# A change to a kernel

A Trainium2 kernel in raw Bass. Each change is traced through the code before it is run; then its result is given, and at the end why.

## The inputs

From the reference program:

~~~python
D_MODEL = 1024
BATCH = 1
SEQ = 512
DEPTH = 2
MLA_HEADS = 8
MLA_Q_LORA = 256
MLA_KV_LORA = 128
MLA_NOPE = 64
MLA_ROPE = 32
MLA_V = 64
MLA_WIDTH = MLA_HEADS * MLA_V
DIFF_HEADS = 4
DIFF_HEAD_DIM = 64
DIFF_WIDTH = DIFF_HEADS * 2 * DIFF_HEAD_DIM
DIFF_ROT = DIFF_HEAD_DIM // 4
ROPE_THETA = 500000.0
Q_BLOCK = 128
DEEPNORM_ALPHA = (2 * DEPTH) ** 0.25
DEEPNORM_BETA = (8 * DEPTH) ** -0.25
LN_EPS = 1e-5
RMS_EPS = 1e-6
IN_SPLITS = (MLA_Q_LORA, MLA_KV_LORA, MLA_ROPE, MLA_WIDTH,
             DIFF_WIDTH, DIFF_WIDTH, DIFF_WIDTH, DIFF_WIDTH, 2 * D_MODEL)
IN_COLS = sum(IN_SPLITS)
SSM_WIDTH = 512
SSM_GROUP = 16
SSM_GROUPS = SSM_WIDTH // SSM_GROUP
SSM_STATE = 64
LOG_DT_MIN = math.log(1e-3)
LOG_DT_MAX = math.log(1e-1)
ATTN_HEADS = 8
HEAD_DIM = 64
ATTN_WIDTH = ATTN_HEADS * HEAD_DIM
D_FF = 2816
FFN_RES = 0.5
N_SUB = 3
IN_WIDTH = SSM_WIDTH + 3 * ATTN_WIDTH + ATTN_HEADS + 2 * D_MODEL
_drawn_inputs = setup_inputs
def setup_inputs(seed=0):
    out = dict(first_inputs(seed))
    for name, value in second_inputs(seed + 1).items():
        if name != "x":
            out[name + "_2"] = value
    return out
def setup_inputs(seed=0):
    import zlib
    import numpy as np
    out = dict(_drawn_inputs(seed))
    spreads = {}
    factors = {'g_q': 8.0,
     'w_q_up': 3.417,
     'g_kv': 8.0,
     'w_kv_up': 3.075,
     'diff_lambda': 2.829,
     'g_diff': 8.0,
     'w_branch_a': 3.06,
     'b_merge': 8.0,
     'mod_b_2': 2.9,
     'norm_pre_2': 4.306,
     'norm_post_2': 5.621,
     'ssm_a_re_2': 200.0,
     'ssm_a_im_2': 65.64,
     'ssm_log_dt_2': 80.832,
     'ssm_b_re_2': 118.52,
     'ssm_b_im_2': 114.736,
     'ssm_c_re_2': 126.632,
     'ssm_c_im_2': 125.856}
    for name, (base, spread) in spreads.items():
        noise = np.random.default_rng([zlib.crc32(name.encode()), seed]).standard_normal(out[name].shape)
        drawn = base * np.exp(spread * noise) if base else spread * noise
        out[name] = __import__('jax').numpy.asarray(drawn.astype(out[name].dtype))
    for name, factor in factors.items():
        out[name] = (out[name] * factor).astype(out[name].dtype)
    return out
~~~

## The kernel

This version passes the check below. Parts that the changes do not touch are left out, as marked.

~~~python
import math
import numpy as np
import concourse.bass as bass
from concourse import mybir
from contextlib import ExitStack
F32 = mybir.dt.float32
F32R = mybir.dt.float32r
ALU = mybir.AluOpType
ACT = mybir.ActivationFunctionType
AX = mybir.AxisListType
P = 128
D = 1024
T = 512
DEPTH = 2
KT = D // P
TT = T // P
HA, QL, KVL, NOPE, ROPE, VH = 8, 256, 128, 64, 32, 64
# ... lines 18 to 35 left out
SW, SG, SN, SP_ = 512, 16, 16, 64
NG = SW // SG
HF = 8
FF = 2816
FT = FF // P
# ... lines 41 to 43 left out
NSUB = 3
# ... lines 45 to 47 left out
class Count:
    def __init__(self, sem):
        self.sem, self.n = sem, 0
    def mark(self, ins):
        ins.then_inc(self.sem, 1)
        self.n = self.n + 1
    def done(self, eng, ins):
        self.mark(ins)
        eng.wait_ge(self.sem, self.n)
# ... lines 57 to 82 left out
        self.hi = [mem(f"w_hi{s}", [P, BLK], F32R) for s in range(RING)]
# ... lines 84 to 86 left out
        self.hi_done, self.lo_done, self.used = sem("w_hi_done"), sem("w_lo_done"), sem("w_used")
# ... lines 88 to 105 left out
    nc.tensor.matmul(out, wl, xh, start=start, stop=False)
    nc.tensor.matmul(out, wh, xl, start=False, stop=False)
    return nc.tensor.matmul(out, wh, xh, start=False, stop=stop)
# ... lines 109 to 111 left out
def values(nc, pe, ring, b0, xh, xl, out, after=None):
# ... lines 113 to 132 left out
        last = nc.tensor.matmul(out[:, t * P:(t + 1) * P], r[:, t:t + 1].broadcast_to([P, P]), ident, start=True, stop=True)
    return last
def first_block(nc, mem, consts, ring, bank, xT, xh, xl, l, w_in, g_q, w_q_up, g_kv, w_kv_up,
                diff_lambda, g_diff, w_branch_a, w_branch_b, b_merge, w_out, ln_gamma, ln_beta,
                lam_dram, c, mod_w, mod_cols):
    ident, rot_a, rot_d, rope_dram, ones, eps = consts
    ctx = ExitStack()
    sems = []
    def sem(name):
        sems.append(ctx.enter_context(nc.semaphore(name)))
        return sems[-1]
    V_GQ, V_GKV, V_GD, V_BM, V_LG, V_LB, V_C, NV = 0, 2, 3, 4, 20, 28, 36, 44
# ... lines 145 to 160 left out
    VA = mem("VA", [P, TT, AW], F32)
    VD = mem("VD", [P, TT, DW], F32)
    QD = mem("QD", [P, HD, T], F32)
    KD = mem("KD", [P, HD, T], F32)
    SG = mem("SG", [P, 2 * TT, T], F32)
# ... lines 166 to 168 left out
    sq = mem("sq", [P, 3, T], F32, over="PTr1")
# ... lines 170 to 194 left out
    acc = mem("acc", [P, T], F32, over="PTr0")
# ... lines 196 to 198 left out
    evac = [sem(f"evacuated{b}") for b in range(8)]
# ... lines 200 to 209 left out
    s_root, s_spread = sem("root_ready"), sem("root_spread")
    s_ctanh, s_mused, s_mturn = sem("c_tanh"), sem("mod_used"), sem("mod_turned")
    s_mload = [sem(f"mod_load{i}") for i in range(len(mraw))]
    s_dve, s_act = sem("dve_step"), sem("act_step")
# ... lines 214 to 249 left out
    before = [max((d for d in range(i) if slot_of[d] == slot_of[i]), default=-1) for i in range(NCH)]
    load_at, at = [], 0
    for i in range(NCH):
# ... lines 253 to 255 left out
        at = max(at, first if before[i] < 0 else chunk_at[before[i]] + 9)
# ... lines 257 to 260 left out
    used, turn = [0] * 8, {}
    def hold(label, b):
        turn[label] = (b, used[b])
        used[b] += 1
# ... lines 265 to 270 left out
    for label, b in (("sum_lat", 4), ("rkr", 6), ("root_q", 5), ("root_kv", 7)):
# ... lines 272 to 315 left out
    for i, label in enumerate(order):
# ... lines 317 to 322 left out
    for i, label in enumerate(order):
# ... lines 324 to 326 left out
    for label, b in ((("mod", NGR - 5), 4), (("mod", NGR - 4), 5), (("out", 4), 6), (("mod", NGR - 3), 7), (("out", 5), 4),
                     (("mod", NGR - 2), 5), (("out", 6), 6), (("out", 7), 7), (("mod", NGR - 1), 4), ("mean", 5), ("var", 6)):
        hold(label, b)
    def free(pe, label):
        b, k = turn[label]
        if k:
            pe.wait_ge(evac[b], k)
        return bank[b]
    def held(label):
        return bank[turn[label][0]]
    def read(ins, label):
        return ins.then_inc(evac[turn[label][0]], 1)
    def wait_read(eng, label):
        b, k = turn[label]
        eng.wait_ge(evac[b], k + 1)
# ... lines 342 to 406 left out
    def _(pe):
# ... lines 408 to 410 left out
        def product(out, n, s, kt, x, x_lo, wait=None, m=P):
            wh, wl = weights(n, s)
            for k in range(kt):
                if wait is not None:
                    pe.wait_ge(wait, k + 1)
                c = slice(k * P, k * P + m)
                last = mm3(nc, out, wh[:, c], wl[:, c], x[:, k, :], x_lo[:, k, :], k == 0, k == kt - 1)
            return last
# ... lines 419 to 437 left out
        def swap(i, src, rot, rows=slice(0, P)):
# ... lines 439 to 522 left out
        def attend_a(h, k):
# ... lines 524 to 528 left out
            ins = nc.tensor.matmul(out[r, :], VA[:, k, h * VH:(h + 1) * VH], PTr[h % 2][:, k, :],
# ... lines 530 to 550 left out
        def attend_d(h, k):
# ... lines 552 to 555 left out
            ins = nc.tensor.matmul(out[:, :], VD[:, k, h * P:(h + 1) * P], PTr[h % 2][:, k, :],
# ... lines 557 to 620 left out
        for i, label in enumerate(("mean", "var")):
# ... lines 622 to 631 left out
    def _(act):
        def hi(n):
            if n < B_END:
                split_hi(nc, act, ring, n, n // 4, n % 4, width(n))
        def copy(dst, label, src, scale=1.0):
# ... lines 637 to 653 left out
        for q, dst, b0, scale in (("qd", QD, B_QD, DH ** -0.5), ("kd", KD, B_KD, 1.0)):
# ... lines 655 to 703 left out
        def exp_d(j):
            for m in range(2):
                act.wait_ge(s_nm, NA + 2 * j + m + 1)
                act.wait_ge(s_tr, NA + max(j - 1, 0))
                read(nc.scalar.activation(PX[2 * (j % 2) + m][:, :], held(("sd", j, m))[:, :], ACT.Exp,
                                          bias=nmax[:, 1, 2 * j + m:2 * j + m + 1],
# ... lines 710 to 717 left out
        def gate(n):
# ... lines 719 to 722 left out
            if kind in ("g1", "g2"):
# ... lines 724 to 728 left out
                read(nc.scalar.activation((G2 if kind == "g2" else G1)[m][:, :], held((kind, m))[:, :], ACT.Tanh, scale=0.5,
                                          bias=half_b[:, i:i + 1]), (kind, m))
# ... lines 731 to 758 left out
    def _(dve):
        step = Count(s_dve)
        V = nc.vector
# ... lines 762 to 810 left out
        for i, label in enumerate(("root_q", "root_q", "root_kv")):
            wait_read(dve, ("lat", i))
            dve.wait_ge(s_spread, i // 2 + 1)
            ins = V.scalar_tensor_tensor(cT[:, i, :], cT[:, i, :], vcol[:, V_GQ + i:V_GQ + i + 1],
# ... lines 815 to 831 left out
        def chunk(i):
# ... lines 833 to 835 left out
            for k in range(2):
                w = mraw[slot][:, k * 512:(k + 1) * 512]
                cc = cs[:, 2 * (i % 4) + k:2 * (i % 4) + k + 1]
                if i % 4 == k == 0:
                    ins = V.tensor_scalar(macc[:, :], w, cc, None, ALU.mult)
                else:
                    ins = V.scalar_tensor_tensor(macc[:, :], w, cc, macc[:, :], ALU.mult, ALU.add)
# ... lines 843 to 904 left out
        def taken(n):
            kind, m = filler(n)
            if kind == "gb":
                gated(4 + m)
            if kind == "ba":
                dve.wait_ge(ring.used, n + 1)
                wait_read(dve, ("g1", m))
                label = (kind, m)
                read(V.scalar_tensor_tensor(G1[m][:, :], G1[m][:, :], 1.0, held(label)[:, :], ALU.add, ALU.mult), label)
                wait_read(dve, label)
            if kind == "bb":
                dve.wait_ge(ring.used, n + 1)
                wait_read(dve, ("g2", m))
                label = (kind, m)
                a, b = G1[m], G2[m]
                read(V.scalar_tensor_tensor(b[:, :], b[:, :], 1.0, held(label)[:, :], ALU.add, ALU.mult), label)
                wait_read(dve, label)
                step.done(dve, V.tensor_tensor(a[:, :], a[:, :], b[:, :], ALU.add))
                step.done(dve, V.tensor_scalar(MH[m][:, :], a[:, :], 0.5, None, ALU.mult))
                V.scalar_tensor_tensor(ML[m][:, :], a[:, :], 0.5, MH[m][:, :].bitcast(F32), ALU.mult, ALU.subtract).then_inc(s_m, 1)
                dve.wait_ge(s_m, m + 1)
# ... lines 926 to 988 left out
        at = {}
        def scaled(m):
            step.mark(V.tensor_tensor(xT[:, m, :], xT[:, m, :], lstd[:, :], ALU.mult))
            at[m] = step.n
# ... lines 993 to 1001 left out
    first, last = min(x.num for x in sems), max(x.num for x in sems)
# ... lines 1003 to 1015 left out
def second_block(nc, mem, consts, ring, bank, xT, xh, xl, l, mod_b, norm_pre,
                 norm_post, ffn_w_in, ffn_w_out, mix_w_in, forget_b, a_re, a_im, log_dt, b_re, b_im,
                 c_re, c_im, ssm_d, glu_w, attn_w_out, mix_w_out, mod_cols):
    ident, mask, ones, eps, u_dram, y_dram = consts
    ctx = ExitStack()
    sems = []
    def sem(name):
# ... lines 1023 to 1029 left out
    modc = mem("modc", [P, NSUB, 3, KT], F32)
    pre_s = mem("pre_s", [P, NSUB, KT], F32)
    post_s = mem("post_s", [P, NSUB, KT], F32)
    prow = mem("prow", [P, P], F32)
    pcol = mem("pcol", [P, 3, GP], F32)
    ldt = mem("ldt", [P, 2], F32)
    Br, Bi = mem("Br", [P, GP, SG], F32), mem("Bi", [P, GP, SG], F32)
    fw = mem("fw", [P, KT, HF], F32)
# ... lines 1038 to 1044 stand in the diff
    ident_r, mask_r = mem("ident_r", [P, P], F32R, over="vrow2"), mem("mask_r", [P, P], F32R, over="prow")
    pick = mem("pick", [HF, HF], F32R)
    big = mem.at
# ... lines 1048 to 1053 stand in the diff
    Cr, Ci = mem("Cr", [P, GP, 9, SG], F32), mem("Ci", [P, GP, 9, SG], F32)
    Btr, Bti = mem("Btr", [P, GP, P], F32), mem("Bti", [P, GP, P], F32)
    Mt = mem("Mt", [P, NG, P], F32)
    T1r, T1i = mem("T1r", [P, GP, P], F32), mem("T1i", [P, GP, P], F32)
# ... lines 1058 to 1063 left out
    mem.at = big
# ... lines 1065 to 1082 left out
    VT = mem("VT", [P, TT, SW], F32, over="Cr")
    PTr = [mem(f"PT2{i}", [P, TT, T], F32, over="Btr", skip=i * 16 * T) for i in range(2)]
    OA = mem("OA", [P, 4, T], F32, over="Cr", skip=16 * T)
    oh, ol = mem("oh", [P, 4, T], F32R, over="Btr"), mem("ol", [P, 4, T], F32R, over="Bti")
    MH, ML = mem("MH2", [P, KT, T], F32R, over="QT2"), mem("ML2", [P, KT, T], F32R, over="Cr")
    fl = [mem(f"fl{i}", [HF, T], F32, over="acc2", skip=i * 4 * T) for i in range(2)]
    cum = fl[1]
    cum_h, cum_l = mem("cum_h", [HF, T], F32R, over="fl0"), mem("cum_l", [HF, T], F32R, over="fl1")
    nmax, rsum, rinv = (mem(x, [P, 32], F32, over="PWr", skip=128 * i) for i, x in enumerate(("nm2", "rs2", "ri2")))
# ... lines 1092 to 1103 stand in the diff
        turn[label] = (b, used[b])
        used[b] += 1
    def hold_loop(label, banks, times):
        turn[label] = {b: used[b] for b in banks}
        for b in banks:
# ... lines 1109 to 1118 stand in the diff
    for q in ("u", "k", "q"):
        for t in range(4):
            hold((q, t), t)
# ... lines 1122 to 1136 left out
        hold(("t", j), 3 + j % 2)
        if j % TT == 0:
            hold(("o", j // TT), 5 + j // TT % 2)
# ... lines 1140 to 1150 stand in the diff
            pe.wait_ge(evac[b], k)
        return bank[b]
    def held(label):
        return bank[turn[label][0]]
    def read(ins, label):
        return ins.then_inc(evac[turn[label][0]], 1)
# ... lines 1157 to 1162 stand in the diff
    B_K, B_Q, B_V, B_MG = B_U + 4, B_U + 8, B_U + 12, B_U + 16
    B_MO = B_MG + 32
    B_END = B_OF[1] + 32
    assert B_MO + 8 == B_IN[1]
    CUT = [0, 6, 12, 17, 22]
# ... lines 1168 to 1179 left out
    def _(sp):
        sp.dma_start(prow[0:GP, :], a_re[bass.ds(l, 1)].rearrange("a (g h) p -> (a g) (h p)", h=2)).then_inc(s["params_in"], 16)
        sp.dma_start(prow[GP:2 * GP, :], a_im[bass.ds(l, 1)].rearrange("a (g h) p -> (a g) (h p)", h=2)).then_inc(s["params_in"], 16)
        sp.dma_start(ldt[2 * GP:3 * GP, :], log_dt[bass.ds(l, 1)].rearrange("a (g h) -> (a g) h", h=2)).then_inc(s["params_in"], 16)
        for dst, ap in ((Br, b_re), (Bi, b_im)):
            sp.dma_start(dst[:, :, :], ap[bass.ds(l, 1)].rearrange("a (g h) p n -> (h p) (a g) n", h=2)).then_inc(s["params_in"], 16)
        with nc.allow_non_contiguous_dma(reason="eight columns and eight numbers"):
            sp.dma_start(fw[:, :, :], mix[:, :, M_F:M_F + HF]).then_inc(s["params_in"], 16)
            sp.dma_start(fb[:, :], forget_b[bass.ds(l, 1)].rearrange("a h -> h a")).then_inc(s["params_in"], 16)
        sp.dma_start(dmat[:, :, :].rearrange("n g m -> n (g m)"), ssm_d[bass.ds(l, 1)].broadcast_to([SG, SW])).then_inc(s["params_in"], 16)
        def ffn(sub):
            def hidden(i):
# ... lines 1192 to 1237 left out
    def _(pe):
# ... lines 1239 to 1241 left out
        def product(out, n, b, kt, x, x_lo, wait=None, off=0, k0=0, total=None, at=0):
            wh, wl = weights(n, b)
            total = total or kt
            for k in range(kt):
                if wait is not None:
                    pe.wait_ge(wait, at + k0 + k + 1)
                cc = slice(off + k * P, off + k * P + P)
                last = mm3(nc, out, wh[:, cc], wl[:, cc], x[:, k0 + k, :], x_lo[:, k0 + k, :],
                           k0 + k == 0, k0 + k == total - 1)
            return last
        def products(labels, n0, x, x_lo, at, banks=None):
            banks = banks or [free(pe, label) for label in labels]
            for k in range(KT):
                pe.wait_ge(s["h_split"], at + k + 1)
                for b in range(4):
                    wh, wl = weights(n0 + b, b) if k == 0 else (ring.hi[b], ring.lo[b])
                    cc = slice(k * P, k * P + P)
# ... lines 1259 to 1278 stand in the diff
                    n = i * 4 + (B_IN[sub] + b)
                    product(bank[b], n, b, KT, xh, xl).then_inc(ring.used, 1)
            for b in range(4):
                if turn[f"in{sub}"][b]:
                    pe.wait_ge(evac[b], turn[f"in{sub}"][b])
# ... lines 1284 to 1299 stand in the diff
        products([("u", t) for t in range(4)], B_U, xh, xl, 8)
        pe.wait_ge(s["c_rows"], 64)
        for i, label in enumerate(("crow_r", "crow_i")):
            out = free(pe, label)
            for t in range(4):
                last = nc.tensor.transpose(out[:, t * P:(t + 1) * P], crow[:, i, t, :, :].rearrange("p d c -> p (d c)"), ident[:, :])
            last.then_inc(s["c_turned"], 1)
        for q, b0 in (("k", B_K), ("q", B_Q)):
            for t in range(4):
                product(free(pe, (q, t)), b0 + t, t, KT, xh, xl).then_inc(ring.used, 1)
# ... lines 1310 to 1314 left out
        for i in range(8):
            src = (T1r, T1i)[i // 4]
# ... lines 1317 to 1336 left out
        for part, label in ((Btr, "xr"), (Bti, "xi")):
# ... lines 1338 to 1370 left out
        def attend(h, k):
# ... lines 1372 to 1376 left out
            ins = nc.tensor.matmul(out[r, k * P:T], VT[:, k, h * 64:(h + 1) * 64], PTr[h % 2][:, k, k * P:T],
                                   start=k == 0, stop=k == TT - 1)
            if k == TT - 1:
                ins.then_inc(s["attended"], 1)
        for j in range(3):
            scores(j)
        for j in range(NI):
            if j + 3 < NI:
                scores(j + 3)
            pe.wait_ge(s["probs"], j + 1)
# ... lines 1387 to 1389 left out
            last.then_inc(s["turned"], 1)
# ... lines 1391 to 1394 left out
        with nc.tensor.Fori(0, KT) as i:
            base = turn["merge"]
            for b, (x, x_lo, kt, ready) in enumerate(((xh, xl, KT, None), (xh, xl, KT, None), (zh, zl, 4, "z_split"), (oh, ol, 4, "o_split"))):
                n = i * 4 + (B_MG + b)
                out = b if b < 3 else 4
                pe.wait_ge(evac[out], i + base[out])
                if ready:
                    pe.wait_ge(s[ready], 4)
                last = product(bank[out], n, b, kt, x, x_lo)
                if b == 2:
                    pe.wait_ge(evac[3], i + base[3])
                    last = product(bank[3], n, b, kt, x, x_lo, off=512)
# ... lines 1407 to 1413 stand in the diff
        def hi(n, i=None, step=0):
            if n >= B_END:
                return
            b = n % 4
            if i is None:
                split_hi(nc, act, ring, n, loads(n, b), b, BLK)
# ... lines 1420 to 1441 stand in the diff
            e = 4 * sub
            b_in, b_of, tin, tout = B_IN[sub], B_OF[sub], turn[f"in{sub}"], turn[f"out{sub}"]
            def gates(i):
                for v in range(2):
                    act.wait_ge(ring.used, i * 4 + (b_in + 2 * v + 1))
                    if not isinstance(i, int):
                        act.wait_ge(s["hidden"], i * 2 + FT * sub)
                    nc.scalar.activation(th[v][:, :], bank[2 * v], ACT.Tanh, scale=0.5).then_inc(s["tanh"], 1)
                    for n in (b_in + 4 + 2 * v, b_in + 5 + 2 * v):
                        if isinstance(i, int):
                            hi(n)
                        else:
                            hi(n, i, 4)
# ... lines 1455 to 1473 stand in the diff
        S = small
        act.wait_ge(s["r_ready"], 1)
        nc.scalar.activation(S["tx"][:, :], S["r"][:, :], ACT.Tanh, scale=0.5).then_inc(s["tanh_r"], 1)
        act.wait_ge(s["x_ready"], 1)
        nc.scalar.activation(S["tx"][:, :], S["x"][:, :], ACT.Tanh, scale=0.5).then_inc(s["tanh_x"], 1)
        act.wait_ge(s["angle_ready"], 1)
        nc.scalar.activation(S["s1"][:, :], S["yr"][:, :], ACT.Sin).then_inc(s["sines"], 1)
        nc.scalar.activation(S["sh"][:, :], S["yr"][:, :], ACT.Sin, scale=0.5).then_inc(s["sines"], 1)
# ... lines 1482 to 1488 left out
        for q, dst, b0, scale in (("k", KTr, B_K, 1.0), ("q", QT, B_Q, 64 ** -0.5)):
# ... lines 1490 to 1496 left out
        act.wait_ge(s["params_in"], 16 * 8)
        nc.scalar.activation(fl[0][:, :], held("f")[0:HF, :], ACT.Abs, bias=fb[:, :]).then_inc(s["f_abs"], 1)
        act.wait_ge(s["f_abs"], 1)
        nc.scalar.activation(fl[0][:, :], fl[0][:, :], ACT.Exp, scale=-1.0).then_inc(s["f_abs"], 1)
        act.wait_ge(s["f_abs"], 2)
        nc.scalar.activation(fl[0][:, :], fl[0][:, :], ACT.Ln, bias=ones[0:HF, 3, 0:1]).then_inc(s["f_log"], 1)
# ... lines 1503 to 1549 left out
        def keep_head(h):
            r = slice(h % 2 * 64, h % 2 * 64 + 64)
            act.wait_ge(s["attended"], h + 1)
# ... lines 1553 to 1555 left out
        for j in range(NI):
# ... lines 1557 to 1560 left out
            if q == 0 and h >= 2:
                act.wait_ge(s["attended"], h - 1)
            act.wait_ge(s["turned"], j + 1)
# ... lines 1564 to 1569 left out
        def merge(i):
            for v, b in enumerate((0, 1, 3)):
                act.wait_ge(ring.used, i * 4 + (B_MG + min(b, 2) + 1))
                if not (isinstance(i, int) and i == 0):
                    act.wait_ge(s["merged"], i)
                nc.scalar.activation(PX[v][:, :], bank[b], ACT.Tanh, scale=0.5).then_inc(evac[b], 1)
                for n in ((B_MG + 4 + v,) if v < 2 else (B_MG + 6, B_MG + 7)):
                    if isinstance(i, int):
                        hi(n + 4 * i)
                    else:
                        hi(n, i, 4)
        merge(0)
        with nc.scalar.Fori(1, KT - 1) as i:
            merge(i)
# ... lines 1584 to 1594 stand in the diff
        step = Count(s["dve_step"])
        V, S = nc.vector, small
        def tt(out, a, b, op):
            step.done(dve, V.tensor_tensor(out, a, b, op))
        def ts(out, a, x, op0, y=None, op1=None):
            ins = V.tensor_scalar(out, a, x, None, op0) if op1 is None else V.tensor_scalar(out, a, x, y, op0, op1)
            step.done(dve, ins)
        def stt(out, a, x, b, op0, op1):
            step.done(dve, V.scalar_tensor_tensor(out, a, x, b, op0, op1))
        MUL, ADD, SUB = ALU.mult, ALU.add, ALU.subtract
# ... lines 1605 to 1612 left out
        read(V.tensor_copy(vcol[:, 0:NV], held("vec")[:, 0:NV]), "vec")
        wait_read(dve, "vec")
        flat = modc[:, :, :, :].rearrange("p i j k -> p (i j k)")
        V.tensor_tensor(flat[:, None, :], mod_cols[:, bass.ds(l, 1), :], vcol[:, None, 0:MODC // P], ADD).then_inc(s["modulation"], 1)
# ... lines 1617 to 1669 stand in the diff
                step.n = i * 2 + base
                for v in range(2):
                    t = th[v]
                    dve.wait_ge(s["tanh"], i * 2 + (FT * sub + v + 1))
                    V.scalar_tensor_tensor(t[:, :], t[:, :], 1.0, bank[2 * v], ADD, MUL).then_inc(evac[2 * v], 1)
                    dve.wait_ge(evac[2 * v], i + (tin[2 * v] + 1))
                    dve.wait_ge(ring.used, i * 4 + (B_IN[sub] + 2 * v + 2))
                    V.tensor_tensor(t[:, :], t[:, :], bank[2 * v + 1], MUL).then_inc(evac[2 * v + 1], 1)
                    dve.wait_ge(evac[2 * v + 1], i + (tin[2 * v + 1] + 1))
                    to = bass.ds(i * 2 + v, 1)
                    ts(HH[:, to, :], t[:, None, :], 0.5, MUL)
                    V.scalar_tensor_tensor(HL[:, to, :], t[:, None, :], 0.5, HH[:, to, :].bitcast(F32), MUL, SUB).then_inc(s["hidden"], 1)
            with nc.vector.Fori(0, FT // 2) as i:
                hidden(i)
            step.n = base + FT
            if sub == 0:
                dve.wait_ge(s["params_in"], 16 * 8)
                V.tensor_copy(prow[2 * GP:3 * GP, :].rearrange("g (h p) -> g h p", h=2),
                              ldt[2 * GP:3 * GP, :, None].broadcast_to([GP, 2, SP_])).then_inc(s["dt_spread"], 1)
                split_dve(nc, dve, step, fwh[:, :, :], fwl[:, :, :], fw[:, :, :]).then_inc(s["f_split"], 1)
                tt(dmat[:, :, :], dmat[:, :, :], ident[0:SG, None, 0:SG].broadcast_to([SG, NG, SG]), MUL)
# ... lines 1691 to 1700 stand in the diff
        f = {x: t[:, :] for x, t in S.items()}
        are, aim, ld = (pcol[:, i, :] for i in range(3))
        ts(f["kf"], ld, 1 / LN2, MUL)
        ts(f["kf"], f["kf"], ROUND, ADD)
        ts(f["kf"], f["kf"], -ROUND, ADD)
        stt(f["r"], f["kf"], -LN2_HI, ld, MUL, ADD)
        V.scalar_tensor_tensor(f["r"], f["kf"], -LN2_LO, f["r"], MUL, ADD).then_inc(s["r_ready"], 1)
        ts(f["k"], f["kf"], -127.0, ALU.max, 128.0, ALU.min)
# ... lines 1709 to 1760 left out
        for i, label in enumerate(("crow_r", "crow_i")):
            dve.wait_ge(s["c_turned"], i + 1)
            for h in range(2):
                r = slice(h * SP_, (h + 1) * SP_)
                src = held(label)[r, :].rearrange("p (q h m) -> p q h m", h=2, m=SG)[:, :, h, :]
                ins = V.tensor_copy(ccol[r, i, :, :], src)
# ... lines 1767 to 1858 left out
        def gelu(j):
# ... lines 1860 to 1865 left out
            if what == 0 and 0 <= t < 4:
# ... lines 1867 to 1870 left out
                V.scalar_tensor_tensor(lv, gt[:, t, :, :], 0.5, zv.bitcast(F32), MUL, SUB).then_inc(s["z_split"], 1)
# ... lines 1872 to 1876 left out
        for j in range(NI):
# ... lines 1878 to 1882 left out
            V.tensor_scalar(PX[j % 4][:, 0:n], PX[j % 4][:, 0:n], rinv[:, j:j + 1], None, MUL).then_inc(s["probs"], 1)
            gelu(j)
        dve.wait_ge(s["attended"], HF)
        for t in range(4):
            wait_read(dve, ("o", 2 * t))
            wait_read(dve, ("o", 2 * t + 1))
            split_dve(nc, dve, step, oh[:, t, :], ol[:, t, :], OA[:, t, :]).then_inc(s["o_split"], 1)
        dve.wait_ge(s["o_split"], 4)
        base, tb = step.n, turn["merge"]
        with nc.vector.Fori(0, KT) as i:
            step.n = i * 3 + base
            dve.wait_ge(evac[3], i + (tb[3] + 1))
            V.scalar_tensor_tensor(PX[2][:, :], PX[2][:, :], 1.0, bank[2], ADD, MUL).then_inc(evac[2], 1)
            dve.wait_ge(evac[2], i + (tb[2] + 1))
            dve.wait_ge(evac[0], i + (tb[0] + 1))
            stt(PX[2][:, :], PX[0][:, :], 1.0, PX[2][:, :], ADD, MUL)
            dve.wait_ge(evac[1], i + (tb[1] + 1))
            dve.wait_ge(ring.used, i * 4 + (B_MG + 4))
            V.scalar_tensor_tensor(PX[1][:, :], PX[1][:, :], 1.0, bank[4], ADD, MUL).then_inc(evac[4], 1)
            dve.wait_ge(evac[4], i + (tb[4] + 1))
            stt(PX[3][:, :], PX[2][:, :], 0.5, PX[1][:, :], MUL, ADD)
            to = bass.ds(i, 1)
            ts(MH[:, to, :], PX[3][:, None, :], 0.5, MUL)
            V.scalar_tensor_tensor(ML[:, to, :], PX[3][:, None, :], 0.5, MH[:, to, :].bitcast(F32), MUL, SUB).then_inc(s["merged"], 1)
# ... lines 1907 to 1914 stand in the diff
    assert last - first + 1 == len(sems)
    nc.sync.sem_clear(range(first, last + 1))
    nc.all_engine_barrier()
    ctx.close()
class Memory:
    def __init__(self, nc, base, end):
        self.nc, self.at, self.end, self.place = nc, base, end, {}
    def __call__(self, name, shape, dtype, over=None, skip=0):
# ... lines 1923 to 1926 left out
        if over is None:
            at = self.at
            self.at += size
            assert self.at <= self.end, (name, self.at - self.end)
        else:
            at = self.place[over] + skip
        self.place[name] = at
        return self.nc.alloc_sbuf_tensor_at(name, shape, dtype, offset=at)
def program(nc, out, arg):
    big_np, rope_np, lam_np = constants()
    rope_dram = nc.inline_tensor(rope_np, name="rotary")
    big = nc.inline_tensor(big_np, name="tables")
    lam_dram = nc.inline_tensor(lam_np, name="lambda_init")
    ctx = ExitStack()
    with ctx:
        base = (nc.sbuf_base + 31) // 32 * 32
        size = (nc.sbuf_usable_end - base) // 32 * 32 - 64
        ctx.enter_context(nc.sbuf_tensor("arena", [P, size // 4], F32))
        mem = Memory(nc, base, base + size)
        bank = [ctx.enter_context(nc.psum_tensor(f"bank{b}", [P, T], F32))[:, :] for b in range(8)]
        tables = mem("tables_sb", [P, big_np.shape[1]], F32)
        ident, rot_a, rot_d, mask = (tables[:, i * P:(i + 1) * P] for i in range(4))
        ones = mem("ones", [P, 4, P], F32)
        eps = mem("eps", [P, 4], F32)
        ring = Ring(mem, None)
        mod_cols = mem("mod_cols", [P, DEPTH, MODC // P], F32)
        xT = mem("xT", [P, KT, T], F32)
        xh = mem("xh", [P, KT, T], F32R)
        xl = mem("xl", [P, KT, T], F32R)
        u_dram, y_dram = (nc.dram_tensor(x, (SW, T), F32, kind="Internal").ap() for x in ("u_scratch", "y_scratch"))
        start = mem.at
        def turn(out_turned):
# ... lines 1959 to 1981 left out
            def _(pe):
                if not out_turned:
                    pe.wait_ge(s_in, 32)
                for i in range(8):
                    for j in range(4):
                        if out_turned:
                            t, k = i // 2, i % 2 * 4 + j
                            src = xT[:, k, t * P:(t + 1) * P]
                        else:
                            src = rows[:, j, i * P:(i + 1) * P]
# ... lines 1992 to 2005 left out
        mem.at = start
# ... lines 2007 to 2032 left out
~~~

## The check

Each version is built for the chip and then run in the instruction-level simulator with its race detector on. The run must end, and the outputs must be finite and agree with the reference within bounds. A version can fail by a data race, a semaphore race, a deadlock, NaN or inf, wrong values, a read of memory that it has not written, or a refusal by the build. The simulator fills memory that was never written with NaN and refuses most reads of bytes that still belong to an earlier tile.

## Change 1, to the kernel above

~~~diff
--- before.py
+++ after.py
@@ -1038,7 +1038,10 @@
     fwh, fwl = mem("fwh", [P, KT, HF], F32R), mem("fwl", [P, KT, HF], F32R)
     macc = [mem(f"th{i}", [P, T], F32) for i in range(2)]
     sqt = [mem(f"sqt{i}", [P, T], F32) for i in range(2)]
-    acc, rstd = mem("acc2", [P, T], F32), mem("rstd", [P, T], F32)
+    acc, roots = mem("acc2", [P, T], F32), mem("rstd", [P, 4, P], F32)
+    warm = mem("warm", [P, 1], F32)
+    post_r, pre_r = roots[:, 0, :], roots[:, 1, :]
+    ms, ms_t = (mem(x, [P, P], F32, over="tables_sb", skip=4 * P * (1 + i)) for i, x in enumerate(("ms", "ms_t")))
     th = macc
     PX = macc + sqt
     dmat = mem("dmat", [SG, NG, SG], F32)
@@ -1048,6 +1051,8 @@
     HH = mem("HH", [P, FT, T], F32R)
     HL = mem("HL", [P, FT, T], F32R)
     y = mem("y", [P, KT, T], F32, over="xh")
+    ysq = [mem(f"ysq{i}", [P, T], F32, over="xl", skip=4 * T * i) for i in range(2)]
+    ycr = [mem(f"ycr{i}", [P, T], F32, over="xl", skip=4 * T * (2 + i)) for i in range(2)]
     mem.at = big
     QT = mem("QT2", [P, HF // 2, T], F32)
     KTr = mem("KT2", [P, HF // 2, T], F32)
@@ -1092,12 +1097,14 @@
     ring.semaphores(sem)
     evac = [sem(f"evacuated{b}") for b in range(8)]
     names = ("vectors_in", "vectors_turned", "vectors_ready", "c_ready", "modulation", "h_split",
-             "square", "square_taken", "square_added", "mean_ready", "rstd_ready", "tanh", "hidden", "params_in", "dt_spread",
+             "square", "square_taken", "y_out", "y_square", "y_cross", "sums_taken", "mean_ready", "root_ready", "root_spread",
+             "tanh", "hidden", "params_in", "dt_spread",
              "tanh_r", "tanh_x", "sines", "r_ready", "x_ready", "angle_ready", "c_rows", "c_turned", "c_cols",
              "b_powers", "b_turned", "c_powers", "k_taps", "m_cleared", "m_in", "u_out", "u_in", "injected",
              "phases", "states", "chunk_out", "y_out", "y_in", "y_sum", "gelu_square", "gelu_arg", "gelu_tanh",
              "skip_added", "z_split", "f_split", "f_logits", "f_abs", "f_log", "cum_ready", "scores", "maxima",
-             "probs", "turned", "attended", "o_split", "merged", "dve_step")
+             "probs", "turned", "attended", "o_split", "merged", "dve_step", "tables", "pre_std", "post_ready",
+             "scaled", "new_mean", "h_high")
     s = {x: sem(x) for x in names}
     used, turn = [0] * 8, {}
     def hold(label, b):
@@ -1109,10 +1116,11 @@
             used[b] += times
     hold("vec", 5)
     hold("norm0", 7)
+    hold("pre0", 4)
     hold_loop("in0", range(4), FT // 2)
     hold_loop("out0", range(2), KT // 2)
-    hold("norm1", 7)
-    hold("norm2", 7)
+    for label, b in (("sq0", 7), ("ysq0", 6), ("ycr0", 5), ("post0", 4), ("pre1", 7)):
+        hold(label, b)
     hold("prow", 5)
     hold("crow_r", 5)
     hold("crow_i", 6)
@@ -1140,11 +1148,12 @@
     hold_loop("merge", range(5), KT)
     for m in range(KT):
         hold(("mo", m), m % 4)
-    hold("norm3", 7)
-    hold("norm4", 7)
+    for label, b in (("sq1", 7), ("ysq1", 6), ("ycr1", 5), ("post1", 4), ("pre2", 7)):
+        hold(label, b)
     hold_loop("in1", range(4), FT // 2)
     hold_loop("out1", range(2), KT // 2)
-    hold("norm5", 7)
+    hold("sq2", 7)
+    hold("post2", 4)
     def free(pe, label):
         b, k = turn[label]
         if k:
@@ -1157,6 +1166,11 @@
     def wait_read(eng, label):
         b, k = turn[label]
         eng.wait_ge(evac[b], k + 1)
+    def taken(i, m):
+        if i == 1:
+            b, k = turn[("mo", m)]
+            return evac[b], k + 1
+        return evac[m % 2], turn[f"out{i // 2}"][m % 2] + m // 2 + 1
     B_IN = (0, 44 + 32 + 16 + 32 + 8)
     B_OF = (B_IN[0] + 44, B_IN[1] + 44)
     B_U = B_OF[0] + 32
@@ -1259,20 +1273,43 @@
                     last = mm3(nc, banks[b], wh[:, cc], wl[:, cc], x[:, k, :], x_lo[:, k, :], k == 0, k == KT - 1)
                     if k == KT - 1:
                         last.then_inc(ring.used, 1)
-        def norm(e):
-            if e % 2 == 0:
-                out = free(pe, f"norm{e}")
-                for k in range(KT):
-                    pe.wait_ge(s["square"], 8 * e + k + 1)
-                    nc.tensor.matmul(out, ones[:, 2, :], sqt[k % 2][:, :], start=k == 0, stop=k == KT - 1).then_inc(
-                        s["mean_ready" if k == KT - 1 else "square_taken"], 1)
-                return
-            pe.wait_ge(s["square_added"], 8 * (e // 2) + 8)
-            nc.tensor.matmul(free(pe, f"norm{e}"), ones[:, 2, :], acc[:, :], start=True, stop=True).then_inc(s["mean_ready"], 1)
+        def sums(out, x, start, stop):
+            for g in range(TT):
+                r = slice(32 * g, 32 * g + 32)
+                last = nc.tensor.matmul(out[r, 0:P], ones[:, 2, 0:32], x[:, g * P:(g + 1) * P], start=start, stop=stop)
+            return last
+        def spread_root(n, label, r):
+            out = free(pe, label)
+            pe.wait_ge(s["root_ready"], n)
+            for g in range(TT):
+                one_row = ident[:, 32 * g:32 * g + 1].broadcast_to([P, P])
+                last = nc.tensor.matmul(out[:, g * P:(g + 1) * P], one_row, r, start=True, stop=True)
+            last.then_inc(s["root_spread"], 1)
+        def entry_norm():
+            out = free(pe, "norm0")
+            for k in range(KT):
+                pe.wait_ge(s["square"], k + 1)
+                sums(out, sqt[k % 2], k == 0, k == KT - 1).then_inc(s["mean_ready" if k == KT - 1 else "square_taken"], 1)
+            spread_root(1, "pre0", pre_r)
+        def out_sums(i, m):
+            for label, x in ([("ysq", ysq), ("ycr", ycr), ("sq", sqt)] if i < 2 else [("sq", sqt)]):
+                out = free(pe, f"{label}{i}") if m == 0 else held(f"{label}{i}")
+                if label == "sq":
+                    pe.wait_ge(*taken(i, m))
+                else:
+                    pe.wait_ge(s["y_square" if label == "ysq" else "y_cross"], 8 * i + m + 1)
+                last = sums(out, x[m % 2], m == 0, m == KT - 1)
+            last.then_inc(s["mean_ready" if m == KT - 1 else "sums_taken"], 1)
+        def exit_norm(i):
+            out_sums(i, KT - 1)
+            spread_root(2 * i + 2, f"post{i}", post_r)
+            if i < 2:
+                spread_root(2 * i + 3, f"pre{i + 1}", pre_r)
         pe.wait_ge(s["vectors_in"], 48)
         nc.tensor.transpose(held("vec")[:, 0:NV], vrow[0:NV, :], ident[0:NV, 0:NV]).then_inc(s["vectors_turned"], 1)
         def ffn(sub):
-            norm(3 * sub + sub)
+            if sub == 0:
+                entry_norm()
             def hidden(i):
                 for b in range(4):
                     pe.wait_ge(evac[b], i + turn[f"in{sub}"][b])
@@ -1284,16 +1321,17 @@
             products(None, B_IN[sub], xh, xl, 16 * sub, bank[0:4])
             with nc.tensor.Fori(1, FT // 2) as i:
                 hidden(i)
-            with nc.tensor.Fori(0, KT // 2) as i:
-                for v in range(2):
-                    pe.wait_ge(evac[v], i + turn[f"out{sub}"][v])
-                    for b in range(4):
-                        n = i * 8 + (B_OF[sub] + 4 * v + b)
+            for m in range(KT):
+                pe.wait_ge(evac[m % 2], m // 2 + turn[f"out{sub}"][m % 2])
+                for b in range(4):
+                    n = 4 * m + (B_OF[sub] + b)
+                    if m == 0:
                         pe.wait_ge(s["hidden"], FT * sub + CUT[b + 1])
-                        product(bank[v], n, b, CUT[b + 1] - CUT[b], HH, HL, k0=CUT[b], total=FT).then_inc(ring.used, 1)
-            norm(3 * sub + sub + 1)
+                    product(bank[m % 2], n, b, CUT[b + 1] - CUT[b], HH, HL, k0=CUT[b], total=FT).then_inc(ring.used, 1)
+                if m:
+                    out_sums(2 * sub, m - 1)
+            exit_norm(2 * sub)
         ffn(0)
-        norm(2)
         pe.wait_ge(s["dt_spread"], 1)
         out = free(pe, "prow")
         nc.tensor.transpose(out[:, 0:3 * GP], prow[0:3 * GP, :], ident[0:3 * GP, 0:3 * GP]).then_inc(s["vectors_turned"], 1)
@@ -1407,7 +1445,9 @@
                 last.then_inc(ring.used, 1)
         for m in range(KT):
             product(free(pe, ("mo", m)), B_MO + m, m % 4, KT, MH, ML, wait=s["merged"] if m == 0 else None).then_inc(ring.used, 1)
-        norm(3)
+            if m:
+                out_sums(1, m - 1)
+        exit_norm(1)
         ffn(1)
     @block.scalar
     def _(act):
@@ -1420,22 +1460,34 @@
             else:
                 per = step // 4
                 split_hi(nc, act, ring, i * step + n, i * per * (2 if b == 2 and B_MG <= n < B_MG + 32 else 1) + loads(n, b), b, BLK)
-        def square(e, k, src):
-            if k >= 2:
-                if e % 2:
-                    act.wait_ge(s["square_added"], 8 * (e // 2) + k - 1)
-                else:
-                    act.wait_ge(s["square_taken"], 7 * (e // 2) + k - 1)
-            nc.scalar.activation(sqt[k % 2][:, :], src, ACT.Square).then_inc(s["square"], 1)
-        def root(e):
-            act.wait_ge(s["mean_ready"], e + 1)
-            read(nc.scalar.activation(rstd[:, :], held(f"norm{e}"), ACT.Sqrt, bias=eps[:, 0:1]), f"norm{e}")
-        def norm_x(e):
+        def sqrt_table():
+            nc.scalar.activation(warm[:, :], eps[:, 0:1], ACT.Sqrt).then_inc(s["tables"], 1)
+        def take_y(i, m, src):
+            if m >= 2:
+                act.wait_ge(s["sums_taken"], 7 * i + m - 1)
+            elif m == 0 and i:
+                act.wait_ge(s["mean_ready"], i + 1)
+            nc.scalar.activation(y[:, m, :], src, ACT.Identity, scale=post_s[:, i, m:m + 1]).then_inc(s["y_out"], 1)
+            if i < 2:
+                nc.scalar.activation(ysq[m % 2][:, :], src, ACT.Square, scale=post_s[:, i, m:m + 1]).then_inc(s["y_square"], 1)
+            return nc.scalar.activation(sqt[m % 2][:, :], src, ACT.Square)
+        def root(r, label):
+            read(nc.scalar.activation(r, held(label)[:, 0:P], ACT.Sqrt, bias=eps[:, 0:1]), label)
+        def exit_norm(i):
+            act.wait_ge(s["mean_ready"], i + 2)
+            root(post_r, f"sq{i}")
+            if i < 2:
+                act.wait_ge(s["new_mean"], i + 1)
+                nc.scalar.activation(pre_r, ms[:, :], ACT.Sqrt, bias=eps[:, 0:1]).then_inc(s["pre_std"], 1)
+        def shift(i, k):
+            if k < KT - 1:
+                act.wait_ge(s["scaled"], 7 * i + k + 1)
+            else:
+                wait_read(act, f"pre{i}")
+            nc.scalar.activation(xh[:, k, :], th[k % 2][:, :], ACT.Identity, bias=modc[:, i, 0, k:k + 1]).then_inc(s["h_high"], 1)
+        def shifts(i):
             for k in range(KT):
-                if e:
-                    act.wait_ge(s["y_sum"], 8 * (e // 2 - 1) + k + 1)
-                square(e, k, xT[:, k, :])
-            root(e)
+                shift(i, k)
         for a, ap in ((V_MB, rows(mod_b)), (V_NP, rows(norm_pre)), (V_NQ, rows(norm_post))):
             act.dma_start(vrow[a:a + ap.shape[0], :], ap).then_inc(s["vectors_in"], 16)
         def ffn(sub):
@@ -1455,19 +1507,28 @@
             gates(0)
             with nc.scalar.Fori(1, FT // 2) as i:
                 gates(i)
+            act.wait_ge(s["post_ready"], 1)
             for m in range(KT):
                 n = b_of + 4 * m
-                for b in range(4):
+                for b in range(4 if m < KT - 1 else 3):
                     hi(n + 4 + b)
                 act.wait_ge(ring.used, n + 4)
-                square(e + 1, m, bank[m % 2])
-                nc.scalar.activation(y[:, m, :], bank[m % 2], ACT.Copy).then_inc(evac[m % 2], 1)
-            root(e + 1)
-        norm_x(0)
+                take_y(2 * sub, m, bank[m % 2]).then_inc(evac[m % 2], 1)
+                if m == KT - 2:
+                    sqrt_table()
+            exit_norm(2 * sub)
+            hi(b_of + 4 * KT + 3)
+        for k in range(KT):
+            if k >= 2:
+                act.wait_ge(s["square_taken"], k - 1)
+            nc.scalar.activation(sqt[k % 2][:, :], xT[:, k, :], ACT.Square).then_inc(s["square"], 1)
+        act.wait_ge(s["mean_ready"], 1)
+        root(pre_r, "norm0")
         for n in range(4):
             hi(B_IN[0] + n)
+        shifts(0)
         ffn(0)
-        norm_x(2)
+        shifts(1)
         for i, ap in enumerate((c_re, c_im)):
             for d in range(2):
                 act.dma_start(crow[:, i, :, d, :], ap[bass.ds(l, 1)].rearrange("a (t g) m p -> (g m) (a t) p", t=4)).then_inc(s["c_rows"], 16)
@@ -1584,11 +1645,14 @@
         merge(KT - 1)
         for m in range(KT):
             act.wait_ge(ring.used, B_MO + m + 1)
-            square(3, m, held(("mo", m)))
-            read(nc.scalar.activation(y[:, m, :], held(("mo", m)), ACT.Copy), ("mo", m))
-            hi(B_MO + 4 + m)
-        root(3)
-        norm_x(4)
+            read(take_y(1, m, held(("mo", m))), ("mo", m))
+            if m < KT - 1:
+                hi(B_MO + 4 + m)
+            if m == 0:
+                sqrt_table()
+        exit_norm(1)
+        hi(B_MO + 4 + KT - 1)
+        shifts(2)
         ffn(1)
     @block.vector
     def _(dve):
@@ -1617,53 +1681,92 @@
         dve.wait_ge(s["modulation"], 1)
         stt(pre_s[:, :, :], modc[:, :, 1, :], 1.0, vcol[:, V_NP:V_NP + 24].rearrange("p (i k) -> p i k", i=NSUB), ADD, MUL)
         tt(post_s[:, :, :], modc[:, :, 2, :], vcol[:, V_NQ:V_NQ + 24].rearrange("p (i k) -> p i k", i=NSUB), MUL)
-        for i in (0, 2):
-            ts(post_s[:, i, :], post_s[:, i, :], 0.5, MUL)
-        def add_square(e, k):
-            dve.wait_ge(s["square"], 8 * e + k + 1)
-            if k == 0:
-                V.tensor_copy(acc[:, :], sqt[0][:, :]).then_inc(s["square_added"], 1)
-            else:
-                V.tensor_tensor(acc[:, :], acc[:, :], sqt[k % 2][:, :], ADD).then_inc(s["square_added"], 1)
-            dve.wait_ge(s["square_added"], 8 * (e // 2) + k + 1)
-        def root(e):
-            wait_read(dve, f"norm{e}")
-            step.done(dve, V.reciprocal(rstd[:, :], rstd[:, :]))
-        def modulate(i):
-            root(2 * i)
+        ts(post_s[:, 0, :], post_s[:, 0, :], 0.5, MUL)
+        V.tensor_scalar(post_s[:, 2, :], post_s[:, 2, :], 0.5, None, MUL).then_inc(s["post_ready"], 1)
+        def cross(i, m):
+            dve.wait_ge(s["y_out"], 8 * i + m + 1)
+            if m >= 2:
+                dve.wait_ge(s["sums_taken"], 7 * i + m - 1)
+            V.tensor_tensor(ycr[m % 2][:, :], y[:, m, :], xT[:, m, :], MUL).then_inc(s["y_cross"], 1)
+        def entry_norm():
+            wait_read(dve, "norm0")
+            V.reciprocal(pre_r, pre_r).then_inc(s["root_ready"], 1)
+            step.done(dve, V.tensor_copy(ms[:, :], held("norm0")[:, 0:P]))
+            dve.wait_ge(s["root_spread"], 1)
             at = {}
             def scaled(k):
-                step.mark(V.scalar_tensor_tensor(th[k % 2][:, :], xT[:, k, :], pre_s[:, i, k:k + 1], rstd[:, :], MUL, MUL))
-                at[k] = step.n
-            scaled(0)
-            for k in range(KT):
-                t, shift = th[k % 2], modc[:, i, 0, k:k + 1]
-                dve.wait_ge(step.sem, at[k])
-                step.mark(V.tensor_scalar(xh[:, k, :], t[:, :], shift, None, ADD))
-                high = step.n
-                if k + 1 < KT:
-                    if k:
-                        dve.wait_ge(s["h_split"], 8 * i + k)
-                    scaled(k + 1)
-                dve.wait_ge(step.sem, high)
-                V.scalar_tensor_tensor(xl[:, k, :], t[:, :], shift, xh[:, k, :].bitcast(F32), ADD, SUB).then_inc(s["h_split"], 1)
-            dve.wait_ge(s["h_split"], 8 * i + KT)
-        def add_part(i):
-            root(2 * i + 1)
-            at = {}
-            def scaled(k):
-                step.mark(V.scalar_tensor_tensor(y[:, k, :], y[:, k, :], post_s[:, i, k:k + 1], rstd[:, :], MUL, MUL))
-                at[k] = step.n
+                ins = V.scalar_tensor_tensor(th[k % 2][:, :], xT[:, k, :], pre_s[:, 0, k:k + 1], held("pre0"), MUL, MUL)
+                ins.then_inc(s["scaled"] if k < KT - 1 else evac[turn["pre0"][0]], 1)
             scaled(0)
             for k in range(KT):
                 if k + 1 < KT:
+                    if k:
+                        dve.wait_ge(s["h_split"], k)
                     scaled(k + 1)
-                dve.wait_ge(step.sem, at[k])
+                low(0, k)
+            dve.wait_ge(s["h_split"], KT)
+        def low(i, k):
+            dve.wait_ge(s["h_high"], 8 * i + k + 1)
+            V.scalar_tensor_tensor(xl[:, k, :], th[k % 2][:, :], modc[:, i, 0, k:k + 1], xh[:, k, :].bitcast(F32), ADD, SUB).then_inc(s["h_split"], 1)
+        def exit_norm(i):
+            label, nxt = f"post{i}", f"pre{i + 1}"
+            wait_read(dve, f"sq{i}")
+            V.reciprocal(post_r, post_r).then_inc(s["root_ready"], 1)
+            if i < 2:
+                dve.wait_ge(s["root_ready"], 2 * i + 2)
+                a, b = f"ysq{i}", f"ycr{i}"
+                read(V.tensor_tensor(ms_t[:, :], held(a)[:, 0:P], post_r, MUL), a)
+                wait_read(dve, a)
+                read(V.scalar_tensor_tensor(ms_t[:, :], held(b)[:, 0:P], 2.0, ms_t[:, :], MUL, ADD), b)
+                wait_read(dve, b)
+                tt(ms_t[:, :], ms_t[:, :], post_r, MUL)
+                tt(ms[:, :], ms[:, :], ms_t[:, :], ADD)
+                V.tensor_scalar(ms[:, :], ms[:, :], 0.0, None, ALU.max).then_inc(s["new_mean"], 1)
+                dve.wait_ge(s["pre_std"], i + 1)
+                V.reciprocal(pre_r, pre_r).then_inc(s["root_ready"], 1)
+            dve.wait_ge(s["root_spread"], 2 * i + 2)
+            at = {}
+            def part(k):
+                ins = V.tensor_tensor(y[:, k, :], y[:, k, :], held(label), MUL)
+                if k == KT - 1:
+                    read(ins, label)
+                else:
+                    step.mark(ins)
+                    at[k] = step.n
+            def added(k):
+                if k == KT - 1:
+                    wait_read(dve, label)
+                else:
+                    dve.wait_ge(step.sem, at[k])
                 V.tensor_tensor(xT[:, k, :], xT[:, k, :], y[:, k, :], ADD).then_inc(s["y_sum"], 1)
-            dve.wait_ge(s["y_sum"], 8 * i + KT)
+            def scaled(k):
+                dve.wait_ge(s["y_sum"], 8 * i + k + 1)
+                if k >= 2:
+                    dve.wait_ge(s["h_split"], 8 * i + 8 + k - 1)
+                ins = V.scalar_tensor_tensor(th[k % 2][:, :], xT[:, k, :], pre_s[:, i + 1, k:k + 1], held(nxt), MUL, MUL)
+                ins.then_inc(s["scaled"] if k < KT - 1 else evac[turn[nxt][0]], 1)
+            part(0)
+            if i == 2:
+                for k in range(KT):
+                    if k + 1 < KT:
+                        part(k + 1)
+                    added(k)
+                dve.wait_ge(s["y_sum"], 8 * i + KT)
+                return
+            added(0)
+            dve.wait_ge(s["root_spread"], 2 * i + 3)
+            scaled(0)
+            for k in range(KT):
+                if k + 1 < KT:
+                    part(k + 1)
+                    added(k + 1)
+                    scaled(k + 1)
+                low(i + 1, k)
+            dve.wait_ge(s["h_split"], 8 * i + 16)
         def ffn(sub):
             part = 2 * sub
-            modulate(part)
+            if sub == 0:
+                entry_norm()
             tin = turn[f"in{sub}"]
             base = step.n
             def hidden(i):
@@ -1691,10 +1794,10 @@
                 ts(pick[:, :], ident[0:HF, 0:HF], -1.0, MUL)
                 step.done(dve, V.tensor_copy(ident_r[:, :], ident))
             for m in range(KT):
-                add_square(2 * part + 1, m)
-            add_part(part)
+                if sub == 0:
+                    cross(0, m)
+            exit_norm(part)
         ffn(0)
-        modulate(1)
         dve.wait_ge(s["vectors_turned"], 2)
         read(V.tensor_copy(pcol[:, :, :].rearrange("p i g -> p (i g)"), held("prow")[:, 0:3 * GP]), "prow")
         wait_read(dve, "prow")
@@ -1907,8 +2010,8 @@
             dve.wait_ge(s["merged"], i + 1)
         step.n = base + 3 * KT
         for m in range(KT):
-            add_square(3, m)
-        add_part(1)
+            cross(1, m)
+        exit_norm(1)
         ffn(1)
     work.close()
     first, last = min(x.num for x in sems), max(x.num for x in sems)
~~~

### Trace

**Step 1. The diff in order.**
- Memory: `rstd` becomes `roots` [P, 4, P] of the same size. `warm` is new. `ms` and `ms_t` lie over `tables_sb` at bytes 512 and 1024. `ysq` and `ycr`, two [P, T] buffers each, lie over `xl`.
- Semaphore names: `square_added` and `rstd_ready` go. `y_out`, `y_square`, `y_cross`, `sums_taken`, `root_ready`, `root_spread`, `tables`, `pre_std`, `post_ready`, `scaled`, `new_mean` and `h_high` come.
- Bank turns: `norm1` to `norm5` are replaced by `pre0`, `sq`, `ysq`, `ycr`, `post` and `pre` on banks 7, 6, 5 and 4.
- `taken(i, m)` returns the evacuation semaphore and value for an output bank.
- PE: `sums`, `spread_root`, `entry_norm`, `out_sums` and `exit_norm`. The output loop of `ffn` is unrolled.
- ACT: `take_y`, `root`, `exit_norm`, `shift` and a warming Sqrt.
- DVE: `cross`, `entry_norm`, `low` and `exit_norm` replace `add_square`, `modulate` and `add_part`.

**Step 2. Memory.** Is anything live under the overlays? `y` lies over `xh`, and `ysq`/`ycr` over `xl`. In `ffn(0)` ACT starts `take_y` after `ring.used` has reached the first output tile, so the `hidden` products have already read `xh` and `xl`. Four buffers of 2048 bytes fill 8192 of the 16384 bytes of `xl`.

`ms` covers `rot_a` and `ms_t` covers `rot_d`. `second_block` takes only `ident` and `mask` (columns 0 and 3) from that table. The order of the block calls is left out, so whether `first_block` runs again afterwards is not decided here.

`ms` is written in the entry norm before `tt(ms, ms, ms_t, ADD)`. `warm` is written and never read. It grows the arena by a few bytes, and the total cannot be formed.

**Step 3. PE sums.** Does `sums` break accumulation? Four matmuls with M=32 write `out[32g:32g+32, 0:128]` of one bank, each starting at m=0. The Trainium skill's PSUM page states that a first matmul clears bits per bank and 32-partition quadrant, so the four groups are independent. Row 32g then holds the sums of token tile g. `spread_root` multiplies `ident[:, 32g]`, broadcast to 128 columns, by `r`. Every output row is r[32g], which is the intended spread. The operands are SBUF and the output is PSUM, so they are legal.

**Step 4. Turns and counts.** `norm0` uses bank 7 turn 0, `sq0` turn 1 and `pre1` turn 2. `norm0` is released by ACT's root, `sq0` by ACT's root and `pre1` by `scaled(7)`. Bank 4 holds `pre0` and then `post0`, released by `scaled(7)` and `part(7)`. `ysq0` and `ycr0` are each released once, by the two DVE reads.

`mean_ready` gets 1 at entry and one per exit, and ACT waits for i+2: 2, 3, 4. `root_ready` goes 1, then 2 and 3, then 4 and 5, then 6. PE waits 2i+2 and 2i+3, and those agree. `sums_taken` gives 7 per i, and ACT's m=2 waits 7i+1.

`taken(0, m)` waits `m//2+1` past the loop's base, and ACT's `take_y(...).then_inc(evac[m % 2], 1)` supplies it. Its Square into `sqt` is the instruction that carries that increment, so `sq` sums see finished data.

**Step 5. The shift chain.** ACT `shift(i, k)` waits `scaled` 7i+k+1 and, for k=7, `pre{i}`. DVE `scaled(k)` rewrites `th[k % 2]` after `h_split` 8i+8+k-1, that is, after `low(k-2)`. `low` waits for `h_high` of the same k, so ACT's read of `th` is finished too. `y` and `xh` share bytes: `shift` overwrites `xh[:, k]` after `scaled(k)`, which follows `added(k)`, the last read of `y[:, k]`. `part(k+1)` touches other columns. The chain is closed.

**Step 6. The name `y_out`.** Is each added name new? The added line reads `"square", "square_taken", "y_out", "y_square", "y_cross", ...`. The unchanged line below still has `"phases", "states", "chunk_out", "y_out", "y_in", "y_sum"`. So `names` holds `y_out` twice. `s = {x: sem(x) for x in names}` calls `sem("y_out")` twice and keeps the second object under one key. Both are appended to `sems`, so `last - first + 1 == len(sems)` still holds and does not catch it.

Every `s["y_out"]`, old or new, is therefore one semaphore. The old user stands in left-out lines. The companions `u_out`, `u_in`, `y_in` and the DRAM tensors `u_scratch` and `y_scratch` indicate DMA completion of the state-space output, counted in 16s.

**Step 7. Values by hand.** In `ffn(0)` ACT's `take_y(0, m)` ends its first activation with `.then_inc(s["y_out"], 1)`, eight times, so the count is 8. DVE's `cross(0, m)` waits m+1, from 1 to 8, and sees only ACT increments.

Next comes the scan. With n transfers of 16 the count runs from 8 to 8+16n. A wait written for 16n is now met when the last transfer has given 8 of its 16. The skill's DMA page states that a transfer raises its semaphore from up to 16 engines that finish independently and that only the full count means all data landed. Such a wait no longer identifies the increments it was written for.

**Step 8. The second use.** `cross(1, 0)` does `dve.wait_ge(s["y_out"], 9)`, meant for ACT's first `take_y(1, 0)`. With even one earlier transfer the count is already 24, so waits 9 to 16 are met by DMA increments. Does another wait order DVE behind ACT? Directly before it stands `dve.wait_ge(s["merged"], i + 1)`, DVE's own increments, and the merge loop's waits on `evac[0]`, `evac[1]` and `evac[3]` cover ACT only up to its `merge`, not `take_y(1, 0)`. For m=0 and m=1 nothing else is waited on. For m≥2, `sums_taken` 7+m-1 covers tile m-2 only.

So `V.tensor_tensor(ycr[m % 2], y[:, m, :], xT[:, m, :], MUL)` may read `y[:, 0, :]`, still the bytes of `xh`, before ACT writes it after `ring.used` reaches `B_MO + 1`. Nothing orders the two.

**Step 9. Remaining places.** `cross(0, m)` is ordered. `tables` is incremented and never waited on, which is harmless. `post_ready` is waited on in both `ffn` calls with value 1 and is set once, which suffices. In the last norm `i == 2` skips `ysq` and `ycr`, and no hold exists for them, consistently. Delaying `hi` of the last ring slot until after `exit_norm` holds up only the next phase's weights, which PE reaches after its own `exit_norm`; no cycle appears.

**Step 10. Weighing.** The arithmetic and bank turns hold. The fault is one semaphore with two kinds of incrementers. The scan's wait, offset by 8, comes first, and then the cross waits 9 to 16 are met by the wrong increments. A wait that different increments can meet is the forecast. An unordered access to `y` is the consequence and ranks second. A refusal of the duplicate name by the builder is possible, but nothing printed supports it.

Verdict before the run: it fails with a semaphore race (chance of passing: 4 in 100).

### Result

The version was refused by the build.

~~~text
AssertionError: semaphore name "y_out" already allocated
  line 2133, in kernel: program(nc, out, arg)
  line 2112, in program: second_block(nc, mem, (ident, mask, ones, eps, u_dram, y_dram), ring, bank, xT, xh, xl, l,
  line 1108, in second_block: s = {x: sem(x) for x in names}
  line 1023, in sem: sems.append(ctx.enter_context(nc.semaphore(name)))
~~~

## Trying a fix

Step 6 found the duplicate in `names`; the builder's assertion `semaphore name "y_out" already allocated`, raised through lines 1108 and 1023, is its direct result. The new norm counter needs its own name in the list, in `take_y` and in `cross`; the scan keeps `y_out`.

~~~diff
--- before.py
+++ after.py
@@ -1098,5 +1098,5 @@
     evac = [sem(f"evacuated{b}") for b in range(8)]
     names = ("vectors_in", "vectors_turned", "vectors_ready", "c_ready", "modulation", "h_split",
-             "square", "square_taken", "y_out", "y_square", "y_cross", "sums_taken", "mean_ready", "root_ready", "root_spread",
+             "square", "square_taken", "y_scaled", "y_square", "y_cross", "sums_taken", "mean_ready", "root_ready", "root_spread",
              "tanh", "hidden", "params_in", "dt_spread",
              "tanh_r", "tanh_x", "sines", "r_ready", "x_ready", "angle_ready", "c_rows", "c_turned", "c_cols",
@@ -1468,5 +1468,5 @@
             elif m == 0 and i:
                 act.wait_ge(s["mean_ready"], i + 1)
-            nc.scalar.activation(y[:, m, :], src, ACT.Identity, scale=post_s[:, i, m:m + 1]).then_inc(s["y_out"], 1)
+            nc.scalar.activation(y[:, m, :], src, ACT.Identity, scale=post_s[:, i, m:m + 1]).then_inc(s["y_scaled"], 1)
             if i < 2:
                 nc.scalar.activation(ysq[m % 2][:, :], src, ACT.Square, scale=post_s[:, i, m:m + 1]).then_inc(s["y_square"], 1)
@@ -1685,5 +1685,5 @@
         V.tensor_scalar(post_s[:, 2, :], post_s[:, 2, :], 0.5, None, MUL).then_inc(s["post_ready"], 1)
         def cross(i, m):
-            dve.wait_ge(s["y_out"], 8 * i + m + 1)
+            dve.wait_ge(s["y_scaled"], 8 * i + m + 1)
             if m >= 2:
                 dve.wait_ge(s["sums_taken"], 7 * i + m - 1)
~~~

Every name in `names` is then distinct. Only `take_y` increments `y_scaled`, eight times per norm, so `cross` waits for 1 to 8 and then 9 to 16 on the right events, and the scan's count starts from zero again. The refusal came before any execution, so a race elsewhere, the overlay of `ms` on the rotary table or the new variance arithmetic may still fail. The printed counts agree, which favours a pass. Chance of passing: 74 in 100.

The patched version passed the check.

The run confirms that the name was the only thing the check objected to; it was simulated, not run on a chip. The patch cures the fault: the wait in `cross` now counts `take_y` alone, and nothing of the change is given up. The three edits were tested together. That "the scan keeps `y_out`" and "the scan's count starts from zero again" are guesses at left-out lines. No printed line shows another place to mend.

## Why change 1 failed

The deciding rule, which comes from the message, is that a semaphore name may not be allocated again while the first semaphore of that name is open. `sem` runs `ctx.enter_context(nc.semaphore(name))`, and `ctx` stays open to the end of `second_block`. The dict comprehension calls `sem` for each entry before it can merge equal keys. Before the change, `names` held that entry once, which protected these lines.

On a chip. The build refuses this version, so no program exists and nothing reaches a chip.

The trace in hindsight. Step 6 found the duplicate, then assumed that `sem("y_out")` could run twice: "calls `sem("y_out")` twice and keeps the second object under one key." `sem` passes the name to `nc.semaphore`, so whether a live name can be reused had to be asked first. Step 10 dismissed it with "nothing printed supports it", though the name is an argument of the allocator, which made a refusal the first event to weigh.

Steps 7 and 8 built the forecast of a semaphore race on a program that never existed. Their increments of 16 and the value 24 rested on a guess from neighbouring names about left-out lines. The unordered read of `y` in step 8 depended on that sharing; in the patched version `cross` waits on `y_scaled`, which only `take_y` increments, so it is absent.

Step 6 also says that both objects are appended to `sems`, so that the assertion on `len(sems)` still holds. The second `nc.semaphore(name)` raises before its `append`, and that assertion is never reached.

To carry over. When a change adds semaphore names, search for each of them in the whole tuple and among all other semaphores open at that point; a repeat is refused when the second one is allocated, before any wait or count matters.
